# A change to a kernel

A Trainium2 kernel in raw Bass. Each change is traced through the code before it is run; then its result is given, and at the end why.

## The inputs

From the reference program:

~~~python
D_MODEL = 1024
BATCH = 1
SEQ = 512
DEPTH = 2
N_MIXERS = 2
N_A_LAYERS = (DEPTH + 1) // 2
N_B_LAYERS = DEPTH // 2
DIL_CONFIGS = ((128, 1), (512, 4), (2048, 16))
N_GROUPS = len(DIL_CONFIGS)
A_HEADS = 8
A_HEAD_DIM = 128
A_WIDTH = A_HEADS * A_HEAD_DIM
A_QKV_COLS = 3 * N_GROUPS * A_WIDTH
B_HEADS = 8
Q_LORA = 256
KV_LORA = 128
NOPE_DIM = 128
ROPE_DIM = 64
V_DIM = 128
QK_DIM = NOPE_DIM + ROPE_DIM
B_IN_COLS = Q_LORA + KV_LORA + ROPE_DIM
D_FF = 4 * D_MODEL
ROPE_THETA = 10000.0
EPS = 1e-6
Q_BLOCK = 128
NEG_FILL = -1e30
DEPTH_2 = 1
D_MIX = D_MODEL
D_ATTN = D_MIX // 2
D_LRU = D_MIX - D_ATTN
HEAD_DIM = 64
V_DIM_2 = 2 * HEAD_DIM
N_ATTN_HEADS = D_ATTN // V_DIM_2
N_LRU_BLOCKS = 8
LRU_BLOCK = D_LRU // N_LRU_BLOCKS
CONV_WIDTH = 4
CONV_PAD = (CONV_WIDTH // 2, CONV_WIDTH - 1 - CONV_WIDTH // 2)
LRU_C = 8.0
MIX_IN = 3 * D_ATTN + 2 * D_LRU
D_FF_2 = ((8 * D_MODEL // 3 + 127) // 128) * 128
N_SUB = 3
_first_inputs = second_inputs
def setup_inputs(seed=0):
    out = dict(first_inputs(seed))
    for name, value in second_inputs(seed + 1).items():
        if name != "x":
            out[name + "_2"] = value
    return out
def setup_inputs(seed=0):
    import zlib
    import numpy as np
    out = dict(_drawn_inputs(seed))
    spreads = {}
    factors = {'norm_mix': 3.663,
     'a_q_gain': 8.0,
     'a_k_gain': 8.0,
     'b_q_a_gain': 8.0,
     'b_kv_a_gain': 4.324,
     'b_q_gain': 8.0,
     'b_k_gain': 8.0,
     'b_ada_2': 4.08,
     'norm_g_2': 4.033,
     'lru_lambda_2': 25.167,
     'conv_w_2': 5.209,
     'conv_b_2': 8.0,
     'lru_w_gate_2': 5.924,
     'lru_b_gate_2': 8.0}
    for name, (base, spread) in spreads.items():
        noise = np.random.default_rng([zlib.crc32(name.encode()), seed]).standard_normal(out[name].shape)
        drawn = base * np.exp(spread * noise) if base else spread * noise
        out[name] = __import__('jax').numpy.asarray(drawn.astype(out[name].dtype))
    for name, factor in factors.items():
        out[name] = (out[name] * factor).astype(out[name].dtype)
    return out
~~~

## The kernel

This version passes the check below. Parts that the changes do not touch are left out, as marked.

~~~python
from contextlib import ExitStack
import numpy as np
import concourse.bass as bass
from concourse import mybir
F32 = mybir.dt.float32
F32R = mybir.dt.float32r
I32 = mybir.dt.int32
ALU = mybir.AluOpType
ACT = mybir.ActivationFunctionType
AX = mybir.AxisListType
P = 128
T = 512
RES = 4
D = 1024
KT = D // P
UNIT = KT * P
EPS = 1e-6
HEADS = 8
# ... lines 19 to 29 left out
A_UNITS = HEADS * 9
U_A = 0
U_AO = U_A + A_UNITS
# ... lines 33 to 40 left out
U_MI = U_S1 + 2 * 3 * HALF
U_MO = U_MI + 20
# ... lines 43 to 54 left out
def slot(u):
    if u < R2:
        return u % 3
    if u < R3:
        return (u - R2) % 4
    return ((R3 - R2) % 4 + (u - R3) % 3) % 4
# ... lines 61 to 76 left out
def build(nc, stream, x_in, cols_in, crow_in, lam_in, pos_in, ada_in, gate_in, rope_in, consts_in, mask_in, out, stop="all"):
    with ExitStack() as ctx:
# ... lines 79 to 98 left out
        w_hi = fixed("w_hi", [P, 4, UNIT], F32R)
        w_lo = fixed("w_lo", [P, 4, UNIT], F32R)
# ... lines 101 to 111 left out
        a_oh = at("a_oh", [P, HEADS, T], arena, F32R)
        a_ol = at("a_ol", [P, HEADS, T], arena + 16 * KB, F32R)
        a_qk = at("a_qk", [P, 2, 5, T], arena + 32 * KB)
        a_mask = at("a_mask", [P, RES, T], arena + 52 * KB)
        a_pt = at("a_pt", [P, RES, T], arena + 60 * KB)
        a_cos = at("a_cos", [P, T], arena + 68 * KB)
        a_sin = at("a_sin", [P, T], arena + 70 * KB)
        a_raw = at("a_raw", [P, 2, T], arena + 72 * KB)
# ... lines 120 to 187 left out
        def bank(b, n=512, o=0):
            return psum[:, b, o:o + n]
        S = {}
# ... lines 191 to 210 left out
        def after(name, idx):
            v = idx + 1 + CREDIT.get(name, 0)
            return S[name], (max(v, 0) if isinstance(v, int) else v)
# ... lines 214 to 221 left out
        def tile_of(t, sl, w):
            return t[:, sl, w * P:(w + 1) * P]
# ... lines 224 to 244 left out
        def sum_event(nn, last=True):
# ... lines 246 to 267 left out
        def _(sp):
            def load_unit(u, sl, use0):
                sp.wait_ge(*after("lo", u - 3))
# ... lines 271 to 294 left out
            def ffn_loads(layer):
                sp.wait_ge(*after(("A_oL", "B_oL")[layer], HEADS - 1))
# ... lines 297 to 323 left out
        def _(pe):
            credits(pe, "mm", "A_T", "A_PV")
            def mm3(o, whi, wlo, xh, xl, start, stop, read=pairs):
                xh, xl = read(xh), read(xl)
                nc.tensor.matmul(o, whi, xh, start=start, stop=False)
                nc.tensor.matmul(o, whi, xl, start=False, stop=False)
                return nc.tensor.matmul(o, wlo, xh, start=False, stop=stop)
            def unit(u, sl, o, xh, xl, ready=None):
                pe.wait_ge(*after("lo", u))
                for k in range(KT):
                    if ready:
                        pe.wait_ge(*ready(k))
                    last = mm3(o, tile_of(w_hi, sl, k), tile_of(w_lo, sl, k), xh[:, k, :], xl[:, k, :], k == 0, k == KT - 1)
                last.then_inc(S["mm"], 1)
            def unit_pair(u, slots, outs, xh, xl, ready, turn=range(KT)):
                pe.wait_ge(*after("lo", u + 1))
                for k in turn:
                    pe.wait_ge(*ready(k))
                    for sl, o in zip(slots, outs):
                        last = mm3(o, tile_of(w_hi, sl, k), tile_of(w_lo, sl, k), xh[:, k, :], xl[:, k, :], k == turn[0], k == turn[-1])
                        if k == turn[-1]:
                            last.then_inc(S["mm"], 1)
# ... lines 346 to 352 left out
            def collected_first(kind, nn):
                pe.wait_ge(*collected(kind, nn, 6))
                nc.tensor.matmul(bank(7), ones[:], nrm[:, 0, :], start=True, stop=False).then_inc(S[kind + "_ms"], 1)
            def collected_last(kind, nn):
                pe.wait_ge(*after(kind + "_sq", 8 * nn + 7))
                nc.tensor.matmul(bank(7), ones[:], sq[:, 1, :], start=False, stop=True).then_inc(S[kind + "_ms"], 1)
# ... lines 359 to 371 left out
            def transposes(src, o, n):
                for b in range(n):
                    last = nc.tensor.transpose(o[:, b * P:(b + 1) * P], src[:, b * P:(b + 1) * P], ident[:])
                return last
            def a_post(h, j, par):
                if j == 0:
                    pe.wait_ge(*after("A_V", 3 * h - 1))
                elif j <= 6:
                    pe.wait_ge(*after("A_ln", 6 * h + j - 1))
                else:
                    pe.wait_ge(*after("A_V", 3 * h + j - 7))
                if j < 6:
                    pe.wait_ge(*after("A_sl", 6 * h + j))
                    c = slice((j % 2) * T, (j % 2 + 1) * T)
                    nc.tensor.matmul(bank(7), ones_r[:], pairs(w_hi[:, 3, c]), start=True, stop=False)
                    nc.tensor.matmul(bank(7), ones_r[:], pairs(w_lo[:, 3, c]), start=False, stop=True).then_inc(S["A_ms"], 1)
                else:
                    pe.wait_ge(*after("A_evac", 9 * h + j))
                    transposes(a_vc if j == 6 else a_raw[:, (par + j) % 2, :], bank(7), RES).then_inc(S["A_vt"], 1)
            def a_scores(g, r0, par):
                q = a_qk[:, par, :, :]
                if r0 == 0:
                    pe.wait_ge(*after("A_rope", 6 * g + 5))
                pe.wait_ge(*after("A_mx", 4 * g + r0 - 1))
                for r in (r0, r0 + 1):
                    for t in range(4):
                        nc.tensor.matmul(psum[32 * t:32 * t + 32, 2 + r % 2, 0:256], q[:, 0, r * P + 32 * t:r * P + 32 * t + 32],
                                         a_k0[:, par, t * P:t * P + 256], start=True, stop=True)
                for r in (r0, r0 + 1):
                    b = 2 + r % 2
                    c = slice(r * P, (r + 1) * P)
                    nc.tensor.matmul(bank(b, P, 256), q[:, 1, c], q[:, 3, c], start=True, stop=True)
                    nc.tensor.matmul(bank(b, P, 384), q[:, 2, c], q[:, 4, c], start=True, stop=True).then_inc(S["A_S"], 1)
            def a_transposes(g, r):
                m = 4 * g + r
                pe.wait_ge(*after("A_p", 2 * m + 1))
                pe.wait_ge(*after("A_pt", m - 2))
                transposes(a_s[:, r % 2, :], bank(4 + r % 2), 4).then_inc(S["A_T"], 1)
            def a_values(g, r):
                m = 4 * g + r
                pe.wait_ge(*after("A_pt", m))
                if r == 0:
                    pe.wait_ge(*after("A_V", 3 * g + 2))
                    pe.wait_ge(*after("A_oL", g - 1))
                for b in (1, 2):
                    last = nc.tensor.matmul(bank(6, P, r * P), a_v[:, b, r * P:(r + 1) * P], a_pt[:, r, (b + 1) * P:(b + 2) * P],
                                            start=(r == 0 and b == 1), stop=(r == 3 and b == 2), skip_group_check=True)
                if r == 3:
                    out = bank(6).rearrange("p (r i) -> p r i", r=RES)
                    for t in range(4):
                        for c in range(2):
                            u = (t + c) % 4
                            last = nc.tensor.matmul(out[:, :, 32 * t:32 * t + 32], a_v[:, 0, u * P:(u + 1) * P],
                                                    a_pt[:, :, c * P + 32 * t:c * P + 32 * t + 32],
                                                    start=False, stop=(c == 1), skip_group_check=True)
                last.then_inc(S["A_PV"], 1)
            def a_head(h, par, project=True, attend=True):
                for j in range(9):
                    n = 9 * h + j
                    if project:
                        pe.wait_ge(*after("A_evac", n - 2))
                        unit(U_A + n, j % 3, bank((par + j) % 2), h_hi, h_lo)
                        if j >= 1:
                            a_post(h, j - 1, par)
                    if attend:
                        if j == 0:
                            a_post(h - 1, 8, 1 - par)
                        if j in (0, 2):
                            a_scores(h - 1, j, 1 - par)
                        if j in (2, 4):
                            a_transposes(h - 1, j - 2)
                            a_transposes(h - 1, j - 1)
# ... lines 444 to 452 stand in the diff
                if kind == "Y":
                    collected_sums(kind, nn)
            def ffn(layer, i, first=False, last=False):
                u0 = (U_F0, U_F1)[layer]
                c = 4 * layer + i
                for j in range(16):
                    if first and j in (0, 2):
                        pe.wait_ge(*after("R_x", 8 * layer + 5 + j))
                    if j < 4:
                        pe.wait_ge(*after("F_x", 8 * c + j - 4))
# ... lines 463 to 466 left out
                    sl = slot(u0 + j)
                    if j == 1:
                        unit_pair(u0 + 16 * i, (slot(u0), sl), (bank(0), bank(1)), *FFN_IN[layer], norm_ready(1 + 2 * layer))
                        if first:
                            collected_sums("N", 1 + 2 * layer)
                    elif 2 <= j < 8:
                        unit(u0 + 16 * i + j, sl, bank(j % 4), *FFN_IN[layer])
                    elif j == 9:
                        unit_pair(u0 + 16 * i + 8, (slot(u0 + 8), sl), (bank(0), bank(1)), f_hi, f_lo,
                                  lambda k: after("F_lo", 8 * c + k))
                    elif j >= 10:
                        unit(u0 + 16 * i + j, sl, bank(j % 4), f_hi, f_lo)
                if last and layer == 1:
                    collected_sums("N", 4)
                    idle_before(4)
            def swiglu(ph, half):
                u0 = (U_S1, U_S2)[ph] + 33 * half
                c = 2 * ph + half
                for n in range(30):
# ... lines 486 to 493 left out
                    if n < 2:
                        if n == 1:
                            unit_pair(u0, (slot(u0), slot(u0 + 1)), (bank(0), bank(1)), h_hi, h_lo, norm_ready((4, 6)[ph]))
                        continue
                    if n < 22:
                        unit(u0 + n, slot(u0 + n), o, h_hi, h_lo)
                        continue
                    d = n - 22
                    for k in range(HALF):
                        w = HALF * d + k
                        u = u0 + 22 + w // KT
                        if w % KT == 0:
                            pe.wait_ge(*after("lo", u))
                        if d == 0:
                            pe.wait_ge(*after("Sw_lo", HALF * c + k))
                        m = mm3(o, tile_of(w_hi, slot(u), w % KT), tile_of(w_lo, slot(u), w % KT),
                                s_hi[:, k, :], s_lo[:, k, :], k == 0, k == HALF - 1)
                        if w % KT == KT - 1:
                            m.then_inc(S["mm"], 1)
# ... lines 513 to 518 left out
            def first_sum(j, free):
                pe.wait_ge(*free)
                pe.wait_ge(*after("A_sl", j))
                c = slice((j % 2) * T, (j % 2 + 1) * T)
                nc.tensor.matmul(bank(7), ones_r[:], pairs(w_hi[:, 3, c]), start=True, stop=False)
                nc.tensor.matmul(bank(7), ones_r[:], pairs(w_lo[:, 3, c]), start=False, stop=True).then_inc(S["A_ms"], 1)
            def first_value(p, src, free=None):
                if free is not None:
                    pe.wait_ge(*free)
                pe.wait_ge(*after("A_evac", p))
                transposes(src, bank(6), RES).then_inc(S["A_vt"], 1)
            unit(0, 0, bank(0), a_oh, a_ol, lambda k: after("E_lo", k))
            unit(1, 1, bank(1), a_oh, a_ol)
            pe.wait_ge(S["par_in"], 32)
            collected_sums("N", 0)
            unit(2, 2, bank(2), a_oh, a_ol)
            pe.wait_ge(*after("pre_v", 0))
            nc.tensor.matmul(bank(5, 2), ones[0:64, :], small[0:64, 12:14], start=True, stop=True).then_inc(S["pre_p"], 1)
            unit_pair(3, (0, 1), (bank(3), bank(4)), h_hi, h_lo, norm_ready(0))
            first_sum(0, after("N_ln", 0))
            pe.wait_ge(*after("pre_a", 0))
            unit(5, 2, bank(5), h_hi, h_lo)
            pe.wait_ge(S["tab_in"], 16 * 4)
            first_value(0, a_vc)
            first_sum(1, after("A_ln", 0))
            pe.wait_ge(*after("A_evac", 0))
            unit(6, 0, bank(0), h_hi, h_lo)
            first_sum(2, after("A_ln", 1))
            pe.wait_ge(*after("A_evac", 1))
            unit(7, 1, bank(1), h_hi, h_lo)
            first_sum(3, after("A_ln", 2))
            first_sum(4, after("A_ln", 3))
# ... lines 551 to 565 stand in the diff
            ffn(0, FFN_CHUNKS - 1, last=True)
            def b_bank_free(e):
                if e < 20:
                    pe.wait_ge(*(after("BI_ev", e) if e < 4 else b_evacuated(e - 4)))
                elif e < 24:
                    pe.wait_ge(*after("B_qs", e - 20))
                else:
                    pe.wait_ge(*after("B_ql", e - 24))
            def b_key_tile(e):
                b_bank_free(e)
                sl = slot(U_BK)
                return mm3(bank(e % 4), tile_of(w_hi, sl, e), tile_of(w_lo, sl, e), b_lh[:, 0, :], b_ll[:, 0, :], True, True, read=lambda t: t)
            def b_value_tile(e):
# ... lines 579 to 581 left out
                whi, wlo = (w[:, slot(U_BV), half * 512:(half + 1) * 512] for w in (w_hi, w_lo))
# ... lines 583 to 586 left out
            def b_query_tile(e):
                b_bank_free(e)
                for k in range(2):
                    u, w = divmod(2 * (e - 16) + k, KT)
                    sl = slot(U_BQ + u)
                    last = mm3(bank(e % 4), tile_of(w_hi, sl, w), tile_of(w_lo, sl, w), b_lh[:, 1 + k, :], b_ll[:, 1 + k, :],
                               k == 0, k == 1)
                return last
# ... lines 595 to 604 left out
            def b_query_sums(g):
# ... lines 606 to 610 left out
                for t in range(4):
                    last = nc.tensor.matmul(o[32 * t:32 * t + 32, :], ones[:, 0:32], b_sqn[:, t, :], start=False, stop=True,
                                            skip_group_check=True)
                last.then_inc(S["Q_ms"], 1)
# ... lines 615 to 628 left out
            pe.wait_ge(*after("lo", U_BK))
# ... lines 630 to 638 left out
            pe.wait_ge(*after("lo", U_BV))
# ... lines 640 to 644 left out
            for e in range(16, 28):
                if e % 4 == 0:
                    pe.wait_ge(*after("lo", U_BQ + (e - 16) // 4))
# ... lines 648 to 675 left out
            def b_values(m):
# ... lines 677 to 683 left out
                for b in range(RES):
                    last = nc.tensor.matmul(bank(4 + h % 2, P, r * P), b_v[:, b, h * P:(h + 1) * P],
                                            b_pt[:, m % 2, b * P:(b + 1) * P], start=(b == 0), stop=(b == 3))
                last.then_inc(S["B_PV"], 1)
# ... lines 688 to 748 left out
            def c_scores(m):
# ... lines 750 to 752 left out
                for s in range(2):
                    half = slice(64 * s, 64 * s + 64)
                    last = nc.tensor.matmul(bank(2 + s), m_qk[half, hd % 2, 0, r * P:(r + 1) * P], m_qk[half, hd % 2, 1, :],
                                            start=True, stop=True)
                last.then_inc(S["C_S"], 1)
# ... lines 758 to 762 left out
            def c_values(m):
# ... lines 764 to 769 left out
                for b in range(RES):
                    last = nc.tensor.matmul(bank(5 + 2 * (hd % 2), P, r * P), m_v[:, hd % 2, b * P:(b + 1) * P],
                                            m_wt[:, b * P:(b + 1) * P], start=(b == 0), stop=(b == 3))
                last.then_inc(S["C_PV"], 1)
# ... lines 774 to 781 left out
            for n in range(2, 20):
                u = U_MI + n
                pe.wait_ge(*after("M_ev", n - 2))
                pe.wait_ge(*after("lo", u))
                for k in range(KT):
# ... lines 787 to 803 left out
                    last = mm3(bank(n % 2), tile_of(w_hi, slot(u), k), tile_of(w_lo, slot(u), k), h_hi[:, k, :], h_lo[:, k, :],
                               k == 0, k == KT - 1)
                last.then_inc(S["mm"], 1)
# ... lines 807 to 827 left out
        def _(act):
            A = nc.scalar.activation
            def split(u, u0=None, more=0):
                u0 = u if u0 is None else u0
                if u0 >= UNITS:
                    return
                act.wait_ge(S[f"raw{slot(u0)}"], 16 * (slot_use(u0) + more + 1))
                act.wait_ge(*after("mm", slot_before(u) if isinstance(u, int) else u - 3))
                A(w_hi[:, slot(u0), :], raw[:, slot(u0), :], ACT.Copy).then_inc(S["hi"], 1)
            def squares(nn, k, src, ready):
                act.wait_ge(*ready)
# ... lines 839 to 841 left out
            def collected_squares(kind, nn, k, src, ready):
                act.wait_ge(*ready)
                if k >= 2:
                    act.wait_ge(*collected(kind, nn, max(k - 2, 1)))
# ... lines 846 to 849 left out
                A(sq[:, k % 2, :], src, ACT.Square).then_inc(S[kind + "_sq"], 1)
# ... lines 851 to 854 left out
            def inverse_root(src, dst, width, ln, lnv, rs, power=-0.5, parted=False):
                to, by = (stored(dst), by_parity(src)) if parted else (dst, src)
                A(to, by, ACT.Ln, bias=col("eps"), scale=1.0 / width).then_inc(S[ln], 1)
                act.wait_ge(*after(ln, lnv))
                A(dst, dst, ACT.Exp, scale=power).then_inc(S[rs], 1)
            def norm(nn, free, shift=None):
                act.wait_ge(*after("N_ms", sum_event(nn)))
                inverse_root(bank(7), rst[:, 0, :], D, "N_ln", nn, "N_rst", parted=True)
                if free is not None:
                    act.wait_ge(*after("mm", free))
                for k in range(KT):
                    act.wait_ge(*scaled(nn, k))
                    if shift is None:
                        A(h_hi[:, k, :], nrm[:, k % 2, :], ACT.Copy).then_inc(S["N_hi"], 1)
                    else:
                        A(h_hi[:, k, :], nrm[:, k % 2, :], ACT.Identity, bias=shift(k)).then_inc(S["N_hi"], 1)
            def gained_high(k, gain, to=h_hi):
                A(stored(to[:, k, :]), by_parity(x[:, k, :]), ACT.Copy, scale=gain).then_inc(S["N_hi"], 1)
            def a_head(h, par, project=True, attend=True, h0=0):
                more = (h - h0) * 3
                for j in range(9):
                    n = 9 * h + j
                    if project:
                        split(U_A + n + 2, U_A + 9 * h0 + j + 2, more)
                        act.wait_ge(*after("mm", U_A + n))
                        if j < 2:
                            act.wait_ge(*after("A_vt", 3 * h - 2 + j))
                        elif j == 6:
                            act.wait_ge(*after("A_vt", 3 * h - 3))
                        else:
                            act.wait_ge(*after("A_qn", 6 * h + min(j - 2, 5)))
                        if j == 6:
                            v = bank((par + j) % 2).rearrange("p (r i) -> p r i", r=RES)
                            A(a_vc[:, 64:T].rearrange("p (i r) -> p r i", r=RES), v[:, :, 0:112], ACT.Copy)
                            A(a_vc[:, 0:64].rearrange("p (i r) -> p r i", r=RES), v[:, :, 112:128], ACT.Copy).then_inc(S["A_evac"], 1)
                        else:
                            if j < 6:
                                q = 6 * h + j
                                act.wait_ge(*after("A_ms", q - 2))
                                A(stored(sq[:, j % 2, :]), by_parity(bank((par + j) % 2)), ACT.Square).then_inc(S["A_sq"], 1)
                            A(a_raw[:, (par + j) % 2, :], bank((par + j) % 2), ACT.Copy).then_inc(S["A_evac"], 1)
                        if j < 6:
                            act.wait_ge(*after("A_sq", q))
                            A(w_hi[:, 3, (j % 2) * T:(j % 2 + 1) * T], sq[:, j % 2, :], ACT.Copy).then_inc(S["A_sh"], 1)
                        if 1 <= j < 7:
                            q = 6 * h + j - 1
                            act.wait_ge(*after("A_ms", q))
                            act.wait_ge(*after("A_qn", q - 2))
                            inverse_root(bank(7), rst[:, (j - 1) % 2, :], P, "A_ln", q, "A_rst")
                    if attend:
                        g = h - 1
                        for s in range(2):
                            if j in (0, 2):
                                act.wait_ge(*after("A_mx", 4 * g + j + s))
                                A(a_s[:, s, :], a_s[:, s, :], ACT.Exp, bias=small[:, s:1 + s], scale=-1.0,
                                  accum_out=small[:, 4 + s:5 + s]).then_inc(S["A_exp"], 1)
                            if j in (2, 4):
                                m = 4 * g + j - 2 + s
                                act.wait_ge(*after("A_T", m))
                                act.wait_ge(*after("A_PV", 4 * g - 1))
                                A(a_pt[:, j - 2 + s, :], bank(4 + s), ACT.Copy).then_inc(S["A_pt"], 1)
                        if j == 7:
                            act.wait_ge(*after("A_PV", 4 * g + 3))
                            A(a_oh[:, bass.ds(g, 1), :].rearrange("p a (c n) -> p (a c) n", c=2), by_parity(bank(6)), ACT.Copy).then_inc(S["A_oH"], 1)
            def outward(u0, rx, nn):
                for o in range(KT):
                    split(u0 + o + 2)
                    if o >= 1:
                        collected_squares("N", nn, o - 1, x[:, o - 1, :], after(rx[0], rx[1] + o - 1))
                        gained_high(o - 1, col("norm_ffn", 4 * (nn - 1) + o - 1), FFN_IN[nn // 2][0])
                collected_squares("N", nn, 7, x[:, 7, :], after(rx[0], rx[1] + 7))
                gained_high(7, col("norm_ffn", 4 * (nn - 1) + 7), FFN_IN[nn // 2][0])
# ... lines 927 to 929 left out
            def ffn(layer, i, first=False, last=False):
                u0 = (U_F0, U_F1)[layer]
                c = 4 * layer + i
                for j in range(16):
# ... lines 934 to 942 left out
                    if j < 8:
                        act.wait_ge(*after("mm", u))
                        act.wait_ge(*after("F_s", 8 * c + j - 2))
                        A(stored(f_r[:, j % 2, :]), by_parity(bank(j % 4)), ACT.Relu).then_inc(S["F_r"], 1)
                    if 1 <= j < 9:
                        act.wait_ge(*after("F_s", 8 * c + j - 1))
                        if j == 1:
                            act.wait_ge(*after("mm", u0 + 16 * i - 1))
                        A(f_hi[:, j - 1, :], f_s[:, (j - 1) % 2, :], ACT.Copy).then_inc(S["F_hi"], 1)
# ... lines 952 to 955 left out
                if last:
                    collected_squares("N", 2 + 2 * layer, 7, x[:, 7, :], after("F_x", 8 * c + 7))
                    if layer == 0:
                        gained_high(7, col("norm_mix", 15))
            def swiglu(ph, half):
                u0 = (U_S1, U_S2)[ph] + 33 * half
                c = 2 * ph + half
                act.preload_act_table_set("silu_and_others")
                for j in range(33):
                    split(u0 + j + 2)
                    if j < 22 and j % 2 == 0:
                        q = HALF * c + j // 2
                        act.wait_ge(*after("mm", u0 + j))
                        act.wait_ge(*after("Sw_s", q - 2))
                        A(stored(s_g[:, q % 2, :]), by_parity(bank(j % 6)), ACT.Silu).then_inc(S["Sw_g"], 1)
                    if 2 <= j <= 22 and j % 2 == 0:
                        q = HALF * c + j // 2 - 1
                        act.wait_ge(*after("Sw_s", q))
                        if j == 2 and c > 0:
                            act.wait_ge(*after("mm", u0 - 1))
                        A(s_hi[:, j // 2 - 1, :], s_s[:, q % 2, :], ACT.Copy).then_inc(S["Sw_hi"], 1)
                    if half == 1 and j == 22:
                        act.preload_act_table_set("natural_log_exp_and_others")
# ... lines 979 to 987 left out
            def post_norm(yy, nn):
                act.wait_ge(*after("Y_ms", 2 * yy + 1))
                inverse_root(bank(7), rst[:, 1, :], D, "Y_ln", yy, "Y_rst")
                if nn is not None:
# ... lines 992 to 994 left out
            act.preload_act_table_set("natural_log_exp_and_others")
            act.wait_ge(S["col_in"], 16)
            def first_high(k):
                act.wait_ge(S[f"x_in{k // 4}"], 16)
                A(stored(a_oh[:, k, :]), by_parity(x[:, k, :]), ACT.Copy, scale=col("norm_mix", k)).then_inc(S["E_hi"], 1)
            def first_square(k):
                collected_squares("N", 0, k, x[:, k, :], (S[f"x_in{k // 4}"], 16))
            def first_split(j):
                act.wait_ge(*after("A_evac", j + 1))
                act.wait_ge(*after("A_ms", j - 2))
# ... lines 1005 to 1014 stand in the diff
                inverse_root(bank(7), rst[:, j % 2, :], P, "A_ln", j, "A_rst")
            for k in range(4):
                first_high(k)
            split(0)
            for k in range(2):
                first_square(k)
            for k in range(4, KT):
                first_high(k)
            split(1)
            for k in range(2, KT):
                first_square(k)
            split(2)
            split(3)
            act.wait_ge(*after("N_ms", sum_event(0)))
            inverse_root(bank(7), a_s[:, 0, :], D, "N_ln", 0, "N_rst")
            split(4)
            act.wait_ge(S["par_in"], 32)
            A(ones_r[:], ones[:], ACT.Copy)
            for k in range(KT):
                act.wait_ge(*scaled(0, k))
                A(h_hi[:, k, :], nrm[:, k % 2, :], ACT.Copy).then_inc(S["N_hi"], 1)
                if k == 3:
                    first_split(0)
            first_split(1)
            act.wait_ge(*after("pre_v", 0))
            act.wait_ge(*after("pre_p", 0))
            A(small[:, 14:16], bank(5, 2), ACT.Exp).then_inc(S["pre_a"], 1)
            split(5)
            first_root(0)
            for j in range(2, 6):
                first_evac(j, j + 1, (0, 0, 3, 4, 5, 0)[j], j - 2)
# ... lines 1046 to 1054 stand in the diff
                a_head(2 * i + 2, 0, h0=2)
            a_head(7, 1, h0=7)
            a_head(8, 0, project=False)
            outward(U_AO, ("R_x", 0), 1)
            split(U_F0 + 2)
            split(U_F0 + 3)
            condition(0)
            lam = COLS["lru_lambda"][0]
            A(small[:, 16:24], cols[:, lam:lam + 8], ACT.Abs).then_inc(S["pre_a"], 1)
            act.wait_ge(*after("pre_a", 1))
            A(small[:, 24:32], small[:, 16:24], ACT.Exp, scale=-1.0).then_inc(S["pre_a"], 1)
            ffn(0, 0, first=True)
# ... lines 1067 to 1070 left out
            ffn(0, FFN_CHUNKS - 1, last=True)
            def b_latent_square(n, src, s, free):
                act.wait_ge(*after("BI_ev", src))
                act.wait_ge(*free)
                A(sq[:, s, :], b_lat[:, src, :], ACT.Square).then_inc(S["BI_sq"], 1)
            def b_latent_high(t):
                act.wait_ge(*after("BI_s", t))
                A(b_lh[:, t, :], nrm[:, t % 2, :], ACT.Copy).then_inc(S["BI_hi"], 1)
            def b_evac(e):
# ... lines 1080 to 1085 left out
                A(dst, bank(e % 4), ACT.Copy).then_inc(S["B_ea"], 1)
            def b_query_rope(c):
                e = 16 + c
                act.wait_ge(*b_out(e))
                A(b_qr[:, c, :], bank(e % 4), ACT.Copy, scale=col("b_q_gain", 1)).then_inc(S["B_qg"], 1)
                A(b_sqr[:, c, :], bank(e % 4), ACT.Square).then_inc(S["B_qs"], 1)
            def b_query_nope(h):
                e = 20 + h
                act.wait_ge(*b_out(e))
                A(h_hi[:, h, :], bank(e % 4), ACT.Copy)
# ... lines 1096 to 1117 left out
            def b_key_high(h):
# ... lines 1119 to 1125 left out
                A(b_kh[:, par, :], nrm[:, 0, :], ACT.Copy).then_inc(S["P_hi"], 1)
                act.wait_ge(*after("P_s", 2 * h + 1))
                A(b_krh[:, par, :], nrm[:, 1, :], ACT.Copy).then_inc(S["P_hi"], 1)
                act.wait_ge(*after("B_rp", 1 + h // 2))
                A(b_qs[half, par, :], b_qr[half, h // 2, :], ACT.Copy).then_inc(S["P_qh"], 1)
# ... lines 1131 to 1137 left out
            A(b_kr[:], b_lat[:, 1, :], ACT.Copy, scale=col("b_k_gain", 1)).then_inc(S["B_kg"], 1)
# ... lines 1139 to 1182 left out
            def b_copy(m):
# ... lines 1184 to 1186 left out
                A(b_pt[:, m % 2, :], bank(2 + m % 2), ACT.Copy).then_inc(S["B_pt"], 1)
            def b_output(h):
                act.wait_ge(*after("B_PV", 4 * h + 3))
                A(stored(h_hi[:, h, :]), by_parity(bank(4 + h % 2)), ACT.Copy).then_inc(S["B_oH"], 1)
# ... lines 1191 to 1229 left out
            def m_evac(n):
                act.wait_ge(*after("mm", U_MI + n))
                if n < 4:
                    dst = m_xr[:, n, 2:2 + T].rearrange("p (i r) -> p r i", r=RES)
                    A(dst, bank(n % 2).rearrange("p (r i) -> p r i", r=RES), ACT.Copy).then_inc(S["M_ev"], 1)
                elif n < 16:
# ... lines 1236 to 1242 left out
                    A(m_tmp[:, n % 2, :], bank(n % 2), ACT.Copy, scale=-C_SCALE if (n - 4) % 3 == 0 else 1.0).then_inc(S["M_ev"], 1)
                else:
                    act.wait_ge(*after("M_h", n - 16))
                    A(m_gl[:, n - 16, :], bank(n % 2), ACT.Copy).then_inc(S["M_ev"], 1)
# ... lines 1247 to 1266 left out
            def m_value(h):
# ... lines 1268 to 1270 left out
                A(m_v[:, h % 2, :], bank(6), ACT.Copy).then_inc(S["M_V"], 1)
            def c_copy(m):
# ... lines 1273 to 1275 left out
                A(m_wt[:], bank(4), ACT.Copy).then_inc(S["C_pt"], 1)
# ... lines 1277 to 1292 left out
            def c_high(hd):
                act.wait_ge(*after("C_s", hd))
                A(o_hi[:, hd, :], nrm[:, 1, :], ACT.Copy).then_inc(S["C_hi"], 1)
# ... lines 1296 to 1304 left out
            def m_rec_high(t):
                act.wait_ge(*after("M_ge", 2 * t + 1))
                A(stored(r_hi[:, t, :]), by_parity(m_gl[:, t, :]), ACT.Copy, scale=0.5).then_inc(S["M_rh"], 1)
            for n in range(20):
                if n != 18:
                    split(U_MI + n + 2)
                if n == 2:
                    act.preload_act_table_set("sigmoid_and_others")
# ... lines 1313 to 1317 left out
                if n == 5:
                    m_sigmoids(3)
                    act.preload_act_table_set("natural_log_exp_and_others")
# ... lines 1321 to 1326 left out
                if n == 8:
                    act.preload_act_table_set("sqrt_and_others")
                    m_sqrts(0)
                    m_sqrts(1)
                    act.preload_act_table_set("natural_log_exp_and_others")
                for k in range(KT):
                    at_step = n * MIX + k
                    if at_step in SOFT_AT:
# ... lines 1335 to 1345 left out
                        if m == 15:
                            split(U_MI + n + 2)
                            act.preload_act_table_set("exp_and_others")
                        if m in (15, 16, 17):
                            m_gelu_tanh(m - 15)
                        if m == 17:
                            act.preload_act_table_set("natural_log_exp_and_others")
                            m_rec_high(0)
                            m_rec_high(1)
                    if at_step in VALUE_AT:
                        m_value(VALUE_AT.index(at_step))
                if n == 7:
                    for t in range(1, 4):
# ... lines 1359 to 1375 stand in the diff
            post_norm(1, 6)
            norm(6, U_MO - 1, lambda k: ada_col(2, 0, k))
            swiglu(1, 0)
            swiglu(1, 1)
            post_norm(2, None)
            for k in range(LAST_ON_PE):
                act.wait_ge(*after("Sw_out", 4 * (KT - 1) + k))
                A(x[:, k, :], last_bank(k), ACT.Copy).then_inc(S["Y_sq"], 1)
        @block.vector
        def _(dve):
            V = nc.vector
            credits(dve, "A_mx", "A_oL", "AD", "ADc", "F_x", "F_s", "F_lo", "B_oL")
            def norm(nn, gain, shift=None, src=None):
                def low(k):
                    dve.wait_ge(*after("N_hi", 8 * nn + k))
                    if shift is None:
# ... lines 1392 to 1404 left out
            def gained_low(nn, k, gain, to=FFN_IN[0]):
                dve.wait_ge(*after("N_hi", 8 * nn + k))
                V.scalar_tensor_tensor(out=stored(to[1][:, k, :]), in0=by_parity(x[:, k, :]), scalar=gain, in1=stored(f32(to[0][:, k, :])),
                                       op0=ALU.mult, op1=ALU.subtract).then_inc(S["N_lo"], 1)
            def collect(kind, nn, k):
                dve.wait_ge(*after(kind + "_sq", 8 * nn + k))
                if k >= 2:
                    dve.wait_ge(*collected(kind, nn, k - 1))
                V.tensor_tensor(nrm[:, 0, :], sq[:, 0, :] if k == 1 else nrm[:, 0, :], sq[:, k % 2, :], ALU.add).then_inc(S[kind + "_ac"], 1)
            def low(u, sl):
                dve.wait_ge(*after("hi", u))
                V.tensor_tensor(w_lo[:, sl, :], raw[:, sl, :], f32(w_hi[:, sl, :]), ALU.subtract).then_inc(S["lo"], 1)
# ... lines 1417 to 1426 left out
            def first_scaled(p, out, src, r):
                dve.wait_ge(*after("mm", U_A + p))
# ... lines 1429 to 1459 left out
            first_scaled(0, a_vc[:, 0:64].rearrange("p (i r) -> p r i", r=RES), v0[:, :, 112:128], rv[:, :, 112:128]).then_inc(S["A_evac"], 1)
            first_scaled(1, a_raw[:, 0, :], bank(1), r0).then_inc(S["A_evac"], 1)
# ... lines 1462 to 1464 left out
            first_scaled(2, a_raw[:, 1, :], bank(2), r0).then_inc(S["A_evac"], 1)
# ... lines 1466 to 1469 left out
            def a_rope(h, j, par):
# ... lines 1471 to 1474 left out
                V.scalar_tensor_tensor(out=t1, in0=a_raw[:, (par + j) % 2, :], scalar=gain, in1=rst[:, j % 2, :],
                                       op0=ALU.mult, op1=ALU.mult).then_inc(S["A_qn"], 1)
                dve.wait_ge(*after("A_qn", q))
# ... lines 1478 to 1488 left out
            def a_square_low(h, j):
                dve.wait_ge(*after("A_sh", 6 * h + j))
                c = slice((j % 2) * T, (j % 2 + 1) * T)
                V.tensor_tensor(w_lo[:, 3, c], sq[:, j % 2, :], f32(w_hi[:, 3, c]), ALU.subtract).then_inc(S["A_sl"], 1)
            def a_value(h, j):
# ... lines 1494 to 1496 left out
                V.tensor_copy(a_v[:, j - 6, :], bank(7)).then_inc(S["A_V"], 1)
            def a_head(h, par, project=True, attend=True):
                g = h - 1
                for j in range(9):
                    for s in range(2):
                        if attend and j in (1, 3):
                            m = 4 * g + j - 1 + s
                            dve.wait_ge(*after("A_exp", m))
                            V.reciprocal(rden[:, s:s + 1], den[:, s:s + 1]).then_inc(S["A_p"], 1)
                            dve.wait_ge(*after("A_p", 2 * m))
                            V.tensor_scalar(a_s[:, s, :], a_s[:, s, :], rden[:, s:s + 1], None, ALU.mult).then_inc(S["A_p"], 1)
                        if attend and j in (0, 2):
                            m = 4 * g + j + s
                            dve.wait_ge(*after("A_S", m))
                            dve.wait_ge(*after("A_T", m - 2))
                            V.memset(small[:, 62 + s:63 + s], 0.0)
                            V.tensor_tensor_reduce(out=a_s[:, s, :], in0=bank(2 + s), in1=a_mask[:, j + s, :], scale=-A_SCALE,
                                                   scalar=-NEG, op0=ALU.add, op1=ALU.min, accum_out=mx[:, s:s + 1]).then_inc(S["A_mx"], 1)
                    if project and j < 6:
                        a_square_low(h, j)
                    if project:
                        low(9 * h + j + 2, (j + 2) % 3)
                    if project and 1 <= j < 7:
                        a_rope(h, j - 1, par)
                    if project and 7 <= j:
                        a_value(h, j - 1)
                    if attend and j == 0:
                        a_value(h - 1, 8)
                    if attend and j == 7:
                        dve.wait_ge(*after("A_oH", g))
                        gg = bass.ds(g, 1)
                        V.tensor_tensor(a_ol[:, gg, :].rearrange("p a (c n) -> p (a c) n", c=2), by_parity(bank(6)),
                                        f32(a_oh[:, gg, :]).rearrange("p a (c n) -> p (a c) n", c=2), ALU.subtract).then_inc(S["A_oL"], 1)
            def first_token_values(i, j):
                dve.wait_ge(*after("A_vt", i))
                V.tensor_copy(a_v[:, j, :], bank(6)).then_inc(S["A_V"], 1)
            a_square_low(0, 0)
            a_square_low(0, 1)
            low(5, 2)
            dve.wait_ge(S["tab_in"], 16 * 4)
            a_rope(0, 0, 0)
            first_token_values(0, 0)
            for j in range(2, 6):
                a_square_low(0, j)
# ... lines 1541 to 1548 stand in the diff
                a_head(2 * i + 2, 0)
            a_head(7, 1)
            a_head(8, 0, project=False)
            def outward(u0, nn):
                for o in range(KT):
                    low(u0 + o + 2, slot(u0 + o + 2))
                    if o >= 2:
                        collect("N", nn, o - 1)
                    if o >= 1:
                        gained_low(nn, o - 1, col("norm_ffn", 4 * (nn - 1) + o - 1), FFN_IN[nn // 2])
                    dve.wait_ge(*after("mm", u0 + o))
                    V.tensor_tensor(x[:, o, :], x[:, o, :], bank(o % 4), ALU.add).then_inc(S["R_x"], 1)
                gained_low(nn, 7, col("norm_ffn", 4 * (nn - 1) + 7), FFN_IN[nn // 2])
# ... lines 1562 to 1569 left out
            def ffn(layer, i, first=False, last=False):
                u0 = (U_F0, U_F1)[layer]
                c = 4 * layer + i
                for j in range(16):
                    u = u0 + 16 * i + j
                    if not (first and j < 2):
                        low(u + 2, slot(u + 2) if last else slot(u0 + j + 2))
# ... lines 1577 to 1593 left out
                    if last and j >= 10:
                        collect("N", 2 + 2 * layer, j - 9)
                    if last and j >= 9 and layer == 0:
                        gained_low(2, j - 9, col("norm_mix", 8 + j - 9))
                    if j >= 8:
                        dve.wait_ge(*after("mm", u))
# ... lines 1600 to 1638 left out
            def b_latent(o):
                dve.wait_ge(*after("mm", U_BIN + o))
# ... lines 1641 to 1824 left out
            def swiglu(ph, half):
                c = 2 * ph + half
                u0 = (U_S1, U_S2)[ph] + 33 * half
# ... lines 1828 to 1830 left out
                ready = u0 + 2
# ... lines 1832 to 1836 left out
                for jj in range(HALF):
# ... lines 1838 to 1844 left out
                    dve.wait_ge(*after("mm", u0 + 2 * jj + 1))
# ... lines 1846 to 2027 left out
            for o in range(KT):
# ... lines 2029 to 2031 left out
                dve.wait_ge(*after("mm", U_MO + o))
# ... lines 2033 to 2167 left out
~~~

## The check

Each version is built for the chip and then run in the instruction-level simulator with its race detector on. The run must end, and the outputs must be finite and agree with the reference within bounds. A version can fail by a data race, a semaphore race, a deadlock, NaN or inf, wrong values, a read of memory that it has not written, or a refusal by the build. The simulator fills memory that was never written with NaN and refuses most reads of bytes that still belong to an earlier tile.

## Change 1, to the kernel above

~~~diff
--- before.py
+++ after.py
@@ -444,9 +444,10 @@
                         if j in (4, 6):
                             a_values(h - 1, j - 4)
                             a_values(h - 1, j - 3)
-            def outward(u0, xh, xl, ready, free, kind, nn, b0=0, turn=range(KT)):
-                pe.wait_ge(*free(1))
-                unit_pair(u0, (slot(u0), slot(u0 + 1)), (bank(b0), bank(b0 + 1)), xh, xl, ready, turn)
+            def outward(u0, xh, xl, ready, free, kind, nn, b0=0, begun=False, turn=range(KT)):
+                if not begun:
+                    pe.wait_ge(*free(1))
+                    unit_pair(u0, (slot(u0), slot(u0 + 1)), (bank(b0), bank(b0 + 1)), xh, xl, ready, turn)
                 for o in range(2, KT):
                     pe.wait_ge(*free(o))
                     unit(u0 + o, slot(u0 + o), bank((o + b0) % 4), xh, xl)
@@ -551,15 +552,41 @@
             pe.wait_ge(*after("A_evac", 6))
             unit(8, 2, bank(0), h_hi, h_lo)
             first_sum(5, after("A_ln", 4))
-            first_value(7, a_raw[:, 1, :], after("A_V", 0))
+            first_value(7, a_pt[:, 0, :], after("A_V", 0))
             pe.wait_ge(*after("A_pad", 0))
             pe.wait_ge(*after("A_ln", 5))
             with pe.Fori(0, 3) as i:
                 a_head(2 * i + 1, 1)
                 a_head(2 * i + 2, 0)
             a_head(7, 1)
-            a_head(8, 0, project=False)
-            outward(U_AO, a_oh, a_ol, lambda k: after("A_oL", k), lambda o: after("R_x", o - 4), "N", 1)
+            def a_out(o, *ks):
+                for k in ks:
+                    pe.wait_ge(*after("A_oL", k))
+                    last = mm3(bank(o), tile_of(w_hi, slot(U_AO + o), k), tile_of(w_lo, slot(U_AO + o), k), a_oh[:, k, :], a_ol[:, k, :],
+                               k == 0, k == KT - 1)
+                    if k == KT - 1:
+                        last.then_inc(S["mm"], 1)
+            a_scores(7, 0, 1)
+            a_post(7, 8, 1)
+            pe.wait_ge(*after("lo", U_AO))
+            a_out(0, 0, 1)
+            a_scores(7, 2, 1)
+            a_transposes(7, 0)
+            a_transposes(7, 1)
+            a_out(0, 2, 3, 4, 5)
+            a_transposes(7, 2)
+            a_transposes(7, 3)
+            a_values(7, 0)
+            a_values(7, 1)
+            pe.wait_ge(*after("lo", U_AO + 1))
+            a_out(1, 0, 1)
+            a_values(7, 2)
+            a_values(7, 3)
+            a_out(0, 6)
+            a_out(1, 2, 3, 4, 5, 6)
+            a_out(0, 7)
+            a_out(1, 7)
+            outward(U_AO, a_oh, a_ol, None, lambda o: after("R_x", o - 4), "N", 1, begun=True)
             ffn(0, 0, first=True)
             with pe.Fori(1, FFN_CHUNKS - 1) as i:
                 ffn(0, i)
@@ -1005,10 +1032,11 @@
                 A(stored(sq[:, j % 2, :]), by_parity(a_raw[:, j % 2, :]), ACT.Square).then_inc(S["A_sq"], 1)
                 act.wait_ge(*after("A_sq", j))
                 A(w_hi[:, 3, (j % 2) * T:(j % 2 + 1) * T], sq[:, j % 2, :], ACT.Copy).then_inc(S["A_sh"], 1)
-            def first_evac(j, p, b, free):
+            def first_evac(j, p, b, free, to=None):
                 act.wait_ge(*after("mm", U_A + p))
-                act.wait_ge(*after("A_qn", free))
-                A(a_raw[:, j % 2, :], bank(b), ACT.Copy).then_inc(S["A_evac"], 1)
+                if free is not None:
+                    act.wait_ge(*after("A_qn", free))
+                A(a_raw[:, j % 2, :] if to is None else to, bank(b), ACT.Copy).then_inc(S["A_evac"], 1)
             def first_root(j):
                 act.wait_ge(*after("A_ms", j))
                 act.wait_ge(*after("A_qn", j - 2))
@@ -1046,9 +1074,9 @@
                 first_split(j)
                 split(j + 4)
                 first_root(j - 1)
+            first_evac(7, 7, 1, None, a_pt[:, 0, :])
             split(10)
             first_root(5)
-            first_evac(7, 7, 1, 5)
             first_evac(8, 8, 0, 5)
             with act.Fori(0, 3) as i:
                 a_head(2 * i + 1, 1, h0=1)
@@ -1359,17 +1387,20 @@
                         m_decay(1, t)
                 if n == 19:
                     c_norm(3)
+                    act.preload_act_table_set("exp_and_others")
                     m_rec_high(2)
                 m_evac(n)
                 if n >= 16:
                     m_gelu_square(n - 16)
             c_high(3)
-            act.preload_act_table_set("exp_and_others")
             m_gelu_tanh(3)
+            split(U_MO + 2)
             m_rec_high(3)
-            act.preload_act_table_set("natural_log_exp_and_others")
             for o in range(KT):
-                split(U_MO + o + 2)
+                if o >= 1:
+                    split(U_MO + o + 2)
+                if o == 1:
+                    act.preload_act_table_set("natural_log_exp_and_others")
                 if o >= 1:
                     y_squares(1, o - 1, after("MO_y", o - 1))
             y_squares(1, 7, after("MO_y", 7))
@@ -1541,8 +1572,8 @@
                 low(j + 4, (j + 4) % 3)
                 a_rope(0, j - 1, 0)
             low(10, 1)
+            first_token_values(1, 1)
             a_rope(0, 5, 0)
-            first_token_values(1, 1)
             dve.wait_ge(S["msk_in"], 16)
             with dve.Fori(0, 3) as i:
                 a_head(2 * i + 1, 1)
~~~

### Trace

1. The hunks in order.
   - PE `outward`: new `begun=False` before `turn`; when set, the opening `free(1)` wait and the `unit_pair` are skipped.
   - PE: `first_value(7, ...)` reads `a_pt[:, 0, :]` instead of `a_raw[:, 1, :]`.
   - PE: `a_head(8, 0, project=False)` is written out and interleaved with `a_out` pieces of units 72 and 73, in banks 0 and 1.
   - ACT: `first_evac` gains `to` and an optional `free`; the call for value 7 moves ahead of `split(10)` and writes `a_pt[:, 0, :]`.
   - ACT: the exp table preload moves to n == 19, `split(U_MO + 2)` moves ahead of `m_rec_high(3)`, and the log table preload moves to o == 1.
   - DVE: `first_token_values(1, 1)` moves ahead of `a_rope(0, 5, 0)`.

2. Are all attention steps of head 7 still issued? The old `a_head(8)` gave: j=0 post(7,8), scores 0; j=2 scores 2, transposes 0, 1; j=4 transposes 2, 3, values 0, 1; j=6 values 2, 3. The new list has the same calls once each. Only post(7,8) and scores(7,0) swap. DVE at j=0 waits `A_S` 28 and 29 first, then `A_vt` 23 in `a_value(7, 8)`, which fits the new order. Nothing is lost.

3. Units 72 and 73: are the products complete and counted? `a_out(0, ...)` gets k = 0,1 / 2..5 / 6 / 7, and `a_out(1, ...)` gets 0,1 / 2..6 / 7. Each has eight k, start at k=0, stop at k=7. The `mm` increments come at `a_out(0, 7)` and then `a_out(1, 7)`, so idx 72 precedes 73. The groups lie in different banks, and the others issued meanwhile use banks 2 to 7. By the Trainium skill's PSUM page, `first_mm` clears only the bank that holds its output, so neither open sum is disturbed.

4. Are weights 72 and 73 ready? DVE `low(9 * h + j + 2, (j + 2) % 3)` with h=7 gives 72 in slot 0 at j=7 and 73 in slot 1 at j=8. `slot` gives (72 - R2) % 4 = 0 and (73 - R2) % 4 = 1 with R2 = 72, the same mapping the old unit pair used. PE waits `lo` 72 before the first piece and `lo` 73 before `a_out(1, 0, 1)`. Slot 0 is rewritten by a later split that waits on `mm`. Closed.

5. Are banks 0 and 1 free? In head 7, par=1: j=7 uses bank 0 and j=8 uses bank 1. `a_post(7, 8, 1)` waits `A_evac` 71, issued before any `a_out`; idx 70 comes earlier on ACT. The earlier Square reads of these banks precede the ACT evacuations too. Had `a_out` come before the post, bank 1 would have been in question; it does not.

6. Is each `a_oh`, `a_ol` slice written before use? Every k waits `A_oL` k, issued by DVE after it read `a_oh` and wrote `a_ol`. Heads 0..6 are complete by j=7 of head 7. Slice 7 is written by ACT and DVE while PE reads slices 2..6 for unit 73: different bytes in the free dimension. The `A_oL` 7 wait stands before `a_out(0, 7)`.

7. Can the tail lock? PE scores 0 needs `A_mx` 27 and `A_rope` 47, both done by DVE in `a_head(7)`. Scores 2 needs `A_mx` 29, whose inputs are `A_S` 29 and `A_T` 27. Transposes 0 needs `A_p` 57, from DVE j=1 through ACT exp 28. DVE `A_mx` 30 needs `A_T` 28, which PE issues without waiting on it. Transposes 2 needs `A_p` 61 and `A_pt` 28; ACT takes exp 30, then `A_T` 28. Values 0 needs `A_V` 23 and `A_oL` 6. `a_out(0, 7)` needs `A_oL` 7, from `A_oH` 7, from `A_PV` 31, which is issued earlier. No cycle.

8. What follows in `outward`? o=2 and o=3 use banks 2 and 3 with `R_x` indices -2 and -1, no real wait. Their last readers are `A_mx` 30 and 31; PE passed `A_p` 61 and 63 in the transposes, which are later on DVE. DVE adds bank 0 after `mm` 72 while PE finishes bank 1; different banks. o=4 waits `R_x` 0. The remaining `outward` callers are left out, so whether one passes `turn` by position is not shown.

9. The first value in `a_pt`. `A_evac` idx: DVE gives 0, 1, 2, the ACT loop gives 3..6, the moved call gives 7, unit 8 gives 8. PE waits idx 7 before transposing `a_pt[:, 0, :]`. The write is [P, 512] from bank 1 after `mm` 7; `a_pt` is declared with the same default type as `a_raw`, and ACT may read PSUM. Bank 1 is next written by unit 9, which waits `A_evac` 7. The next writer of `a_pt[:, 0]` waits `A_T` 0, issued by PE after this transpose; the Trainium skill's TensorE page says MATMULs complete in program order. Arena bytes 60 to 62 KiB hold `a_pt` row 0; other tiles placed there are in left-out lines.

10. The dropped wait on `A_qn` 5 protected `a_raw[:, 1]`, no longer written by this call. Its next writer is unit 9's copy, parity (1 + 0) % 2 = 1, whose own wait is `A_vt` 1. That wait alone does not cover the read by `a_rope(0, 5, 0)`. Does another? `first_evac(8, 8, 0, 5)` waits `A_qn` 5 on the same ACT queue beforehand, so the read is finished. Unit 8 stays in `a_raw[:, 0]`, where `a_post(0, 8, 0)` reads it.

11. The DVE swap. `first_token_values(1, 1)` waits `A_vt` 1. PE reaches it after `first_sum(5, A_ln 4)`, with `A_V` 0 and `A_evac` 7. These need ACT root 4 and the moved evacuation, neither needing `A_qn` 5. PE waits `A_ln` 5 only afterwards. ACT `first_root(5)` needs `A_ms` 5 and `A_qn` 3. Then `a_rope` 5 runs and frees `first_evac(8)`. No cycle.

12. The closing ACT moves. Splits: n=19 gives U_MI+21 = U_MO+1, then U_MO+2, then o=1..7 give U_MO+3..9; the order of `hi` is kept. The moved split needs its raw load, gated by `lo` U_MO-1, already needed by unit U_MI+19, and an earlier `mm`; `m_evac(19)` has waited on U_MI+19. It therefore does not need `m_rec_high(3)`. The tables: between the exp preload and o=1 the printed calls are Copy, squares and the last tanh, and the ScalarE page puts tanh and copy in that set. `c_norm(3)` precedes the switch; `post_norm`, with Ln, follows the return.

13. No fault is established. The riskiest new accesses are the early bank 0 and 1 sums, closed by `A_evac` 71 in `a_post(7, 8, 1)`, and unit 9's write to `a_raw[:, 1]`, closed by the `A_qn` 5 wait of `first_evac(8, 8, 0, 5)`. Unseen arena tenants and `outward` callers are the residual doubt. The forecast is a pass.

Verdict before the run: it passes the check (chance of passing: 85 in 100).

### Result

The version passed the check. It also gave the right result on a Trainium2 chip.

## Why change 1 passed

A near version failed with a data race:

~~~text
RaceCondition: Single-core race (core 0)
WRITE(a_raw_73) without proper synchronization with prior op READ(a_raw_73) which is DVE instruction #82, but this WRITE is only synchronized with DVE instructions through #75.
[cut]
~~~

From that version to this one:

~~~diff
--- before.py
+++ after.py
@@ -1078,5 +1078,5 @@
             split(10)
             first_root(5)
-            first_evac(8, 8, 0, 4)
+            first_evac(8, 8, 0, 5)
             with act.Fori(0, 3) as i:
                 a_head(2 * i + 1, 1, h0=1)
~~~

The riskiest place is `a_raw[:, 1, :]`. `a_rope(0, 5, 0)` reads it on DVE. The next writer is the copy of unit 9 in `a_head(1, 1)`: parity (1 + 0) % 2 = 1. Its own waits are `mm` 9, `A_vt` 1 and, through the square, `A_ms` 4; none needs `A_qn` 5.

Before the change two calls ahead of that copy on the ACT queue waited on `A_qn` 5: `first_evac(7, 7, 1, 5)` and `first_evac(8, 8, 0, 5)`. The change sends value 7 to `a_pt[:, 0, :]` with no such wait, and DVE now runs `first_token_values(1, 1)` before that rope. Only `first_evac(8, 8, 0, 5)` remains. Its own target, `a_raw[:, 0, :]`, was last read by rope 4, so `A_qn` 4 would cover that write. Index 5 serves the later write on the same ACT queue.

The near version waited on `A_qn` 4 there and raced: a WRITE to `a_raw_73` against the READ by DVE #82, ordered only through #75. The message does not name the writing instruction; likely it is unit 9's copy against rope 5's read.

The rule comes from the code and the message: each overwrite of a buffer that another engine read needs a wait that reaches the last reader, directly or earlier on its queue. The chip also gave the right result; no chip run of the near version is shown.

The trace in hindsight. Step 10 decided it: it found that `A_vt` 1 does not cover rope 5's read and named the `A_qn` 5 wait of `first_evac(8, 8, 0, 5)`, the line the near version weakened. Recounted: `A_evac` 71, `A_rope` 47, `A_p` 57, 61 and 63, and splits up to U_MO + 9 all agree.

Steps 8 and 9 left open the other `outward` callers and the arena tenants; step 4 leaned on R2, whose value is left out. The pass shows no fault there in this version. Step 12 judged only printed calls between the table loads; bodies such as `m_gelu_square` are left out, and the right result on the chip shows no harm there.

To carry over. When an evacuation is sent to another buffer and its wait dropped, find the next writer of the old buffer and check that a wait on its own queue still reaches the last reader, even a wait attached to a write elsewhere.
